# A change to a kernel

A Trainium2 kernel in raw Bass. Each change is traced through the code before it is run; then its result is given, and at the end why.

## The inputs

From the reference program:

~~~python
D_MODEL = 1024
BATCH = 1
SEQ = 1024
DEPTH = 2
N_A = DEPTH // 2
N_B = DEPTH - N_A
D_RNN = D_MODEL
LRU_BLOCK_W = 256
LRU_BLOCKS = D_RNN // LRU_BLOCK_W
CONV_W = 4
LRU_C = 8.0
N_HEADS = 16
HEAD_DIM = D_MODEL // N_HEADS
Q_BLOCK = 128
D_FF = ((8 * D_MODEL + 3 * 256 - 1) // (3 * 256)) * 256
EPS = 1e-6
kernel_name = "hawk_fox_yoco_hybrid"
_drawn_inputs = setup_inputs
def setup_inputs(seed: int = 0) -> dict:
    key = jax.random.key(seed)
    ks = jax.random.split(key, 20)
    f32 = jnp.float32
    nrm = lambda k, shape, fan_in: jax.random.normal(k, shape, f32) * (fan_in ** -0.5)
    gain = lambda k, shape: 1.0 + 0.01 * jax.random.normal(k, shape, f32)
    x = jax.random.normal(ks[0], (BATCH, SEQ, D_MODEL), f32)
    norm_mix = gain(ks[1], (DEPTH, D_MODEL))
    norm_ffn = gain(ks[2], (DEPTH, D_MODEL))
    w_ffn_in = nrm(ks[3], (DEPTH, D_MODEL, 2 * D_FF), D_MODEL)
    w_ffn_out = nrm(ks[4], (DEPTH, D_FF, D_MODEL), D_FF)
    w_rec_in = nrm(ks[5], (N_A, D_MODEL, 2 * D_RNN), D_MODEL)
    conv_w = nrm(ks[6], (N_A, CONV_W, D_RNN), CONV_W)
    conv_b = 0.01 * jax.random.normal(ks[7], (N_A, D_RNN), f32)
    w_lru_gates = nrm(ks[8], (N_A, LRU_BLOCKS, LRU_BLOCK_W, 2 * LRU_BLOCK_W), LRU_BLOCK_W)
    b_lru_gates = 0.01 * jax.random.normal(ks[9], (N_A, LRU_BLOCKS, 2 * LRU_BLOCK_W), f32)
    u = jax.random.uniform(ks[10], (N_A, D_RNN), f32, 0.9, 0.999)
    s = u ** (1.0 / LRU_C)
    lru_param = jnp.log(s) - jnp.log1p(-s)
    w_rec_out = nrm(ks[11], (N_A, D_RNN, D_MODEL), D_RNN)
    norm_kv = gain(ks[12], (D_MODEL,))
    w_kvf = nrm(ks[13], (D_MODEL, 2 * D_MODEL + N_HEADS), D_MODEL)
    b_forget = jnp.linspace(1.0, 5.0, N_HEADS, dtype=f32) + 0.1 * jax.random.normal(ks[14], (N_HEADS,), f32)
    w_q = nrm(ks[15], (N_B, D_MODEL, D_MODEL), D_MODEL)
    w_o = nrm(ks[16], (N_B, D_MODEL, D_MODEL), D_MODEL)
    norm_final = gain(ks[17], (D_MODEL,))
    return {"x": x, "norm_mix": norm_mix, "norm_ffn": norm_ffn, "w_ffn_in": w_ffn_in,
            "w_ffn_out": w_ffn_out, "w_rec_in": w_rec_in, "conv_w": conv_w, "conv_b": conv_b,
            "w_lru_gates": w_lru_gates, "b_lru_gates": b_lru_gates, "lru_param": lru_param,
            "w_rec_out": w_rec_out, "norm_kv": norm_kv, "w_kvf": w_kvf, "b_forget": b_forget,
            "w_q": w_q, "w_o": w_o, "norm_final": norm_final}
def setup_inputs(seed=0):
    import zlib
    import numpy as np
    out = dict(_drawn_inputs(seed))
    spreads = {}
    factors = {'norm_mix': 8.0,
     'norm_ffn': 17.058,
     'b_lru_gates': 8.0,
     'norm_kv': 101.22,
     'norm_final': 189.783,
     'conv_b': 3.266}
    for name, (base, spread) in spreads.items():
        noise = np.random.default_rng([zlib.crc32(name.encode()), seed]).standard_normal(out[name].shape)
        drawn = base * np.exp(spread * noise) if base else spread * noise
        out[name] = __import__('jax').numpy.asarray(drawn.astype(out[name].dtype))
    for name, factor in factors.items():
        out[name] = (out[name] * factor).astype(out[name].dtype)
    return out
~~~

## The kernel

This version passes the check below. Parts that the changes do not touch are left out, as marked.

~~~python
import concourse.bass as bass
from concourse import mybir
from contextlib import ExitStack
F32 = mybir.dt.float32
F32R = mybir.dt.float32r
BF16 = mybir.dt.bfloat16
ALU = mybir.AluOpType
ACT = mybir.ActivationFunctionType
AX = mybir.AxisListType
P = 128
BANK = 512
EPS = 1e-6
# ... lines 13 to 85 left out
def hawk_fox_yoco(nc, x, norm_mix, norm_ffn, w_ffn_in, w_ffn_out, w_rec_in, conv_w, conv_b,
                  w_lru_gates, b_lru_gates, lru_param, w_rec_out, norm_kv, w_kvf, b_forget,
                  w_q, w_o, norm_final, out):
    S, D = x.shape[1], x.shape[2]
    KT = D // P
# ... lines 91 to 96 left out
    PAIRS = HEADS * HD // P
# ... lines 98 to 141 left out
    with ExitStack() as life:
        def sb(name, shape, dt, at=life):
            return at.enter_context(nc.sbuf_tensor(name, shape, dt))
        def sem(name):
            return life.enter_context(nc.semaphore(name))
        resid = sb("resid", [P, KT, S], F32)
# ... lines 148 to 196 left out
            with ExitStack() as sums:
                t2_sum = sb("t2_sum", [P, 4, BANK], F32, sums)
            part_l["T4"] = sb("t4l", [P, 4, BANK], F32R, ffn0)
            part_h["B12"], part_l["B12"] = part_h["T4"], part_l["T3"]
            t_sum = [sb(f"t_sum{b}", [P, BANK], F32, ffn0) for b in range(2)]
            with ExitStack() as sq_end:
                sq_ffn0 = [sb(f"sq_ffn0_{b}", [P, S], F32, sq_end) for b in range(4)]
            gate_up = [[sb(f"{n}{b}", [P, S], F32, ffn0) for n in ("gate", "up")] for b in range(2)]
            with ExitStack() as sq_start:
                sq_rec = [sb(f"sq_rec{b}", [P, S], F32, sq_start) for b in range(4)]
            hh = sb("hh", [P, 2, S], F32R, ffn0)
            hl = sb("hl", [P, 2, S], F32R, ffn0)
            raw_ffn = [sb(f"raw_ffn{b}", [P, 2 * S], F32, ffn0) for b in range(2)]
        with ExitStack() as att:
            kh = sb("kh", [P, 2, S], F32R, att)
            kl = sb("kl", [P, 2, S], F32R, att)
            q_tmp = sb("q_tmp", [P, S], F32, att)
            xh = sb("xh", [P, KT, S], F32R, att)
            xl = sb("xl", [P, KT, S], F32R, att)
            raw_att, wh_att, wl_att = [], [], []
            for s in range(2):
                raw_att.append(sb(f"raw_att{s}", [P, 1024], F32, att))
                wh_att.append(sb(f"wh_att{s}", [P, 1024], F32R, att))
                wl_att.append(sb(f"wl_att{s}", [P, 1024], F32R, att))
            raw_f = sb("raw_f", [P, 1024], F32, att)
            wh_f = sb("wh_f", [P, 1024], F32R, att)
            wl_f = sb("wl_f", [P, 1024], F32R, att)
            qs = sb("qs", [P, 2, S], F32R, att)
            q2 = sb("q2", [P, 2, S], F32R, att)
            vs = sb("vs", [P, 2, QB, 2, HD], F32R, att)
            probs = [sb(f"probs{b}", [P, 2, S // (b + 1)], F32, att) for b in range(2)]
            pth = [sb(f"pth{b}", [P, BANK], F32R, att) for b in range(2)]
            ptl = [sb(f"ptl{b}", [P, BANK], F32R, att) for b in range(2)]
            kv_tmp = sb("kv_tmp", [P, S], F32, att)
            rinv = sb("rinv", [P, S], F32, att)
            o_low = [sb(f"o_low{b}", [HD, 2 * P], F32, att) for b in range(2)]
            nmax = sb("nmax", [P, 2 * QB], F32, att)
            rsum = sb("rsum", [P, 2 * QB], F32, att)
            rinv_rows = sb("rinv_rows", [2 * QB, P], F32, att)
        with ExitStack() as ffn1:
            with ExitStack() as att_end:
                sq_att = [sb(f"sq_att{b}", [P, S], F32, att_end) for b in range(2)]
            second_pair = [sb(f"{n}_second1", [P, S], F32, ffn1) for n in ("gate", "up")]
            raw_ffn1 = [sb("raw_ffn1_0", [P, 2 * S], F32, ffn1)]
            ring_h1 = [sb("ring_h1_0", [P, BANK], F32R, ffn1)]
            ring_l1 = [sb("ring_l1_0", [P, BANK], F32R, ffn1)]
            part_h1, part_l1 = {}, {}
            with ExitStack() as end:
                row_sq = [sb(f"row_sq{b}", [P, S], F32, end) for b in range(2)]
            for c in ("T1", "T2", "T3"):
                part_h1[c] = sb(f"{c.lower()}h1", [P, 4, BANK], F32R, ffn1)
                part_l1[c] = sb(f"{c.lower()}l1", [P, 4, BANK], F32R, ffn1)
            part_h1["T4"] = sb("t4h1", [P, 4, BANK], F32R, ffn1)
            with ExitStack() as sums:
                t2_sum1 = sb("t2_sum1", [P, 4, BANK], F32, sums)
            part_l1["T4"] = sb("t4l1", [P, 4, BANK], F32R, ffn1)
            first_pair = [sb(f"{n}_first1", [P, S], F32, ffn1) for n in ("gate", "up")]
            w_sum1 = [sb(f"w_sum1_{b}", [P, BANK], F32, ffn1) for b in range(2)]
            raw_ffn1.append(sb("raw_ffn1_1", [P, 2 * S], F32, ffn1))
            t_sum1 = [sb(f"t_sum1_{b}", [P, BANK], F32, ffn1) for b in range(2)]
            with ExitStack() as end:
                rows_alt = [sb(f"rows_alt{b}", [P, S], F32, end) for b in range(4)]
                gfinal = sb("gfinal", [P, D], F32, end)
            for c in ("B11", "B21", "B22"):
                part_h1[c] = sb(f"{c.lower()}h1", [P, 4, BANK], F32R, ffn1)
                part_l1[c] = sb(f"{c.lower()}l1", [P, 4, BANK], F32R, ffn1)
            with ExitStack() as plain:
                part_h1["B12"] = sb("b12h1", [P, 4, BANK], F32R, plain)
                part_l1["B12"] = sb("b12l1", [P, 4, BANK], F32R, plain)
            hh1 = sb("hh1", [P, 2, S], F32R, ffn1)
            hl1 = sb("hl1", [P, 2, S], F32R, ffn1)
            ring_h1 += [sb(f"ring_h1_{b}", [P, BANK], F32R, ffn1) for b in range(1, RING)]
            ring_l1 += [sb(f"ring_l1_{b}", [P, BANK], F32R, ffn1) for b in range(1, RING)]
        w_o_h, w_o_l = (part_h1["B21"][:, 2 * n:2 * n + 2, :].rearrange("p k n -> p (k n)") for n in range(2))
        raw += [None, kv_tmp, *raw_att, raw_f]
        wh += [None, w_o_h, *wh_att, wh_f]
        wl += [None, w_o_l, *wl_att, wl_f]
        ps = [life.enter_context(nc.psum_tensor(f"ps{s}", [P, S], F32)) for s in range(4)]
        t_ps = [ps[2][:, b * BANK:(b + 1) * BANK] for b in range(2)]
        o_ps = ps[3][:, 0:2 * P]
        f_ps = ps[3][:, BANK:2 * BANK]
        spill = nc.dram_tensor("spill", [KT, P, S], F32, kind="Internal").ap()
        rinv_dram = nc.dram_tensor("rinv_dram", [2, S], F32, kind="Internal").ap()
        vec_loaded = sem("vec_loaded")
        bforget_loaded = sem("bforget_loaded")
        x_loaded = [sem(f"x_loaded{c}") for c in range(X_PARTS)]
        loaded = [sem(f"loaded{s}") for s in range(9)]
        hi_ready = [sem(f"hi_ready{s}") for s in range(9)]
        lo_ready = [sem(f"lo_ready{s}") for s in range(9)]
        drained = [sem(f"drained{s}") for s in range(4)]
        const_ready = sem("const_ready")
        const_zero = sem("const_zero")
        vec_filled = sem("vec_filled")
        lru_step = sem("lru_step")
        xt_filled = sem("xt_filled")
        in_filled = sem("in_filled")
        gates_filled = sem("gates_filled")
        kq_filled = sem("kq_filled")
        v_filled = sem("v_filled")
        f_drained = sem("f_drained")
        out_filled = sem("out_filled")
        stat_filled = sem("stat_filled")
        xh_ready = sem("xh_ready")
        sq_ready = sem("sq_ready")
        sq_summed = sem("sq_summed")
        xl_ready = sem("xl_ready")
        rstd_ready = sem("rstd_ready")
        conv_step = sem("conv_step")
        conv_ready = sem("conv_ready")
        ch_ready = sem("ch_ready")
        cl_ready = sem("cl_ready")
        gelu_ready = sem("gelu_ready")
        lru_act = sem("lru_act")
        lru_dve = sem("lru_dve")
        y_ready = sem("y_ready")
        yh_ready = sem("yh_ready")
        yl_ready = sem("yl_ready")
        silu_ready = sem("silu_ready")
        h_ready = sem("h_ready")
        hh_ready = sem("hh_ready")
        hl_ready = sem("hl_ready")
        forget_filled = sem("forget_filled")
        forget_dve = sem("forget_dve")
        forget_act = sem("forget_act")
        c_ready = sem("c_ready")
        kl_zeroed = sem("kl_zeroed")
        ones_ready = sem("ones_ready")
        vt_filled = sem("vt_filled")
        s_filled = sem("s_filled")
        t_filled = sem("t_filled")
        o_filled = sem("o_filled")
        kh_ready = sem("kh_ready")
        kl_ready = sem("kl_ready")
        kdup_ready = sem("kdup_ready")
        q2_ready = sem("q2_ready")
        w_gained = sem("w_gained")
        qh_ready = sem("qh_ready")
        ql_ready = sem("ql_ready")
        vh_ready = sem("vh_ready")
        sel_ready = sem("sel_ready")
        nmax_ready = sem("nmax_ready")
        pth_ready = sem("pth_ready")
        ptl_ready = sem("ptl_ready")
        pt_used = sem("pt_used")
        o_low_ready = sem("o_low_ready")
        o_added = sem("o_added")
        o_scaled = sem("o_scaled")
        rsum_turned = sem("rsum_turned")
        rinv_stored = sem("rinv_stored")
        rinv_loaded = sem("rinv_loaded")
        spilled = sem("spilled")
        reloaded = [sem(f"reloaded{k}") for k in range(KT)]
        early_filled = sem("early_filled")
        oh_ready = sem("oh_ready")
        ol_ready = sem("ol_ready")
        gfinal_loaded = sem("gfinal_loaded")
        turned = sem("turned")
        token_rows_ready = sem("token_rows_ready")
        total_ready = sem("total_ready")
        token_root = sem("token_root")
        inv_ready = sem("inv_ready")
        final_ready = sem("final_ready")
        stored = [sem(f"stored{b}") for b in range(4)]
        F0 = FeedForward(0, "recE", ORDER["recE"], ["g2", "u2", "g1", "u1"],
                         [(c, k) for c in ("B21", "B11", "B22", "B12") for k in range(4)], 9)
        F1 = FeedForward(1, "attE", list(range(KT)), ["g1", "u1", "g2", "u2"],
# ... lines 363 to 387 left out
        def token_rows(b):
            return resid[:, :, b * P:(b + 1) * P]
# ... lines 390 to 536 left out
        def _(sp):
# ... lines 538 to 553 left out
            with sp.Fori(1, BLOCKS - 1) as b:
# ... lines 555 to 592 left out
            def load_groups(F):
# ... lines 594 to 599 left out
                with sp.Fori(1, (GROUPS - 1) // 2) as it:
                    for d in range(2):
                        load_group(F, (it, d))
# ... lines 603 to 610 left out
            for j, (kind, i) in enumerate((("K", 0), ("Q", 0), ("V", 0), ("K", 1), ("Q", 1))):
                if kind == "V":
                    for k in range(KT):
                        slot, n = tiles.use("ffn0E", k)
                        sp.wait_ge(drained[slot], n)
                        sp.dma_start(spill[k], resid[:, k, :]).then_inc(spilled, 16)
                load(pieces.use("attA", j), att_piece(kind, i))
            with sp.Fori(0, (PAIRS - 2) // 2) as it:
                for d in range(2):
                    for j, (kind, ahead) in enumerate((("V", 0), ("K", 1), ("Q", 1))):
                        load(pieces.use("attL", 3 * d + j, it), att_piece(kind, it * 2 + (1 + d + ahead)))
# ... lines 622 to 624 left out
            for k in range(PAIRS - 1):
                sp.wait_ge(ol_ready, 4 + k // 2 + 1)
                sp.dma_start(resid[:, k, :], spill[k]).then_inc(reloaded[k], 16)
# ... lines 628 to 631 left out
            sp.dma_start(resid[:, PAIRS - 1, :], spill[PAIRS - 1]).then_inc(reloaded[PAIRS - 1], 16)
# ... lines 633 to 638 left out
            for b in range(QB):
                sp.wait_ge(final_ready, b + 1)
                sp.dma_start(out[0, b * P:(b + 1) * P, :], rows_alt[b % 4][:, :]).then_inc(stored[b % 4], 16)
            for b in range(4):
                sp.wait_ge(stored[b], 16 * (QB // 4))
        @block.gpsimd
        def _(pool):
# ... lines 646 to 651 left out
            for m in (ident, identb):
                pool.affine_select(out=m[:, :], in_=m[:, :], compare_op=ALU.not_equal, fill=1.0, base=0,
                                   pattern=[[-1, P]], channel_multiplier=1)
            pool.affine_select(out=maskb[:, :], in_=maskb[:, :], compare_op=ALU.is_ge, fill=NEG, base=0,
                               pattern=[[-1, P]], channel_multiplier=1)
            pool.affine_select(out=negsel[:, :], in_=negsel[:, :], compare_op=ALU.not_equal, fill=-1.0, base=0,
                               pattern=[[-1, HEADS]], channel_multiplier=1).then_inc(const_zero, 1)
            pool.wait_ge(const_zero, 2)
            for n, base in enumerate((-32, -64, -96)):
                last = pool.affine_select(out=negsel[:, :], in_=negsel[:, :], compare_op=ALU.not_equal, fill=-1.0,
                                          base=base, pattern=[[-1, HEADS]], channel_multiplier=1)
                last.then_inc(const_ready if n == 2 else const_zero, 1)
                pool.wait_ge(const_ready if n == 2 else const_zero, 1 if n == 2 else 3 + n)
            def gain_piece(use, gain, n=P):
                slot, count = use
                pool.wait_ge(loaded[slot], count * 16)
                w = raw[slot][:, :].rearrange("p (k n) -> p k n", k=KT)[:, :, 0:n]
                g = vec[:, gain:gain + KT].unsqueeze(2).broadcast_to([P, KT, n])
                pool.tensor_tensor(w, w, g, ALU.mult).then_inc(w_gained, 1)
            def select(i):
                for j in range(2):
                    other = slice((1 - j) * HD, (2 - j) * HD)
                    pool.tensor_copy(q2[other, j, :], negsel[other, bass.ds(i * 2 + j, 1)].broadcast_to([HD, S])
                                     ).then_inc(sel_ready, 1)
                    pool.wait_ge(sel_ready, i * 2 + (j + 1))
            def scale_o(i):
                pool.wait_ge(rinv_loaded, i * 32 + 32)
                pool.wait_ge(o_added, i * UNITS + UNITS)
                o = resid[:, i, :] if isinstance(i, int) else resid[:, bass.ds(i, 1), :]
                r = rinv[:, :] if isinstance(i, int) else rinv[:, :].unsqueeze(1)
                pool.tensor_tensor(o, o, r, ALU.mult).then_inc(o_scaled, 1)
            def pool_pair(i, uses, next_k=None, with_p=True):
                pool.wait_ge(ql_ready, i * 2 + 2)
                if with_p:
                    gain_piece(uses["Q"], GAIN["Q"])
                if not (isinstance(i, int) and i == 0):
                    scale_o(i - 1)
                if with_p:
                    pool.wait_ge(o_added, i * UNITS + 4)
                    gain_piece(uses["nextV"], GAIN["V"])
                    if next_k is not None:
                        gain_piece(next_k, GAIN["K"])
                    pool.wait_ge(s_filled, i * (2 * QB) + 2 * QB)
                    pool.wait_ge(w_gained, GAINED["V"](i + 1) + (next_k is not None))
                    select(i + 1)
            def run_squares(seg):
                for k in range(1, KT):
                    pool.wait_ge(sq_ready, STAT[seg] * KT + k + 1)
                    if k > 1:
                        pool.wait_ge(sq_summed, SUMMED[seg] + k - 1)
                    pool.tensor_tensor(sq(seg, 0), sq(seg, 0), sq(seg, k), ALU.add).then_inc(sq_summed, 1)
            run_squares("start")
            slot, n = pieces.use("recE", 0)
            pool.wait_ge(loaded[slot], n * 16)
            pool.wait_ge(*REC_END[0])
            pool.tensor_copy(wh[slot][:, :], raw[slot][:, :]).then_inc(hi_ready[slot], 1)
            pool.wait_ge(hi_ready[slot], n)
            gain_piece(pieces.use("forget", 0), V_KV, HEADS)
            gain_piece(pieces.use("attA", 0), GAIN["K"])
            gain_piece(pieces.use("attA", 1), GAIN["Q"])
            gain_piece(pieces.use("attA", 2), GAIN["V"])
            pool.wait_ge(w_gained, GAINED["V"](0))
            pool.wait_ge(stat_filled, STAT["ffn0E"] + 1)
            pool.memset(ones_row, 1.0).then_inc(ones_ready, 1)
            pool.wait_ge(ones_ready, 1)
            select(0)
            gain_piece(att_uses(0)["K"], GAIN["K"])
            pool.wait_ge(w_gained, GAINED["K"](1))
            pool.wait_ge(forget_filled, 1)
            for j in range(2):
                pool.memset(kl[(1 - j) * HD:(2 - j) * HD, j, :].bitcast(F32), 0.0).then_inc(kl_zeroed, 1)
                pool.wait_ge(kl_zeroed, j + 1)
            pool_pair(0, att_uses(0), att_uses(None, 0, 0)["K"])
            with pool.Fori(0, (PAIRS - 2) // 2 - 1) as it:
                for d in range(2):
                    nxt = att_uses(None, it, 1) if d == 0 else att_uses(None, it + 1, 0)
                    pool_pair(it * 2 + (d + 1), att_uses(None, it, d), nxt["K"])
            last = (PAIRS - 2) // 2 - 1
            pool_pair(PAIRS - 3, att_uses(None, last, 0), att_uses(None, last, 1)["K"])
            pool_pair(PAIRS - 2, att_uses(None, last, 1))
            pool_pair(PAIRS - 1, att_uses(PAIRS - 1, None, 1), with_p=False)
            scale_o(PAIRS - 1)
            run_squares("attE")
        @block.tensor
        def _(pe):
            halves = [slice(0, BANK), slice(BANK, S)]
            def claim(use):
                slot, n = use
                pe.wait_ge(drained[slot], n - 1)
                return ps[slot]
            def term_product(acc, term, first, final):
                w_hi, w_lo, x_hi, x_lo = term
                for p, (w, v) in enumerate(((w_hi, x_hi), (w_hi, x_lo), (w_lo, x_hi))):
                    for h in halves:
                        last = pe.matmul(acc[:, h], w, v[:, h], start=(first and p == 0), stop=(final and p == 2))
                return last
            def split_product(acc, terms):
                last = None
                for k, term in enumerate(terms):
                    last = term_product(acc, term, k == 0, k == len(terms) - 1)
                return last
            def stationary(slot, k, n, width):
                at = k * width + n * P
                return wh[slot][:, at:at + P], wl[slot][:, at:at + P]
            def in_tile(piece, tile, x=(rxh, rxl)):
                slot, n = piece
                acc = claim(tile)
                pe.wait_ge(lo_ready[slot], n)
                split_product(acc, [(*stationary(slot, k, 0, P), x[0][:, k, :], x[1][:, k, :])
                                    for k in range(KT)]).then_inc(in_filled, 1)
            def out_tiles(piece, tile_uses, hi, lo):
                slot, n = piece
                for m, tile in enumerate(tile_uses):
                    acc = claim(tile)
                    if m == 0:
                        pe.wait_ge(lo_ready[slot], n)
                    split_product(acc, [(*stationary(slot, k, m, BANK), hi[:, k, :], lo[:, k, :])
                                        for k in range(2)]).then_inc(out_filled, 1)
            def run_stat(seg):
                claim(tiles.use(seg, 8))
                pe.wait_ge(sq_summed, SUMMED[seg] + RUN_SUMS)
                for h in halves:
                    last = pe.matmul(ps[tiles.use(seg, 8)[0]][:, h], ones[:, :], sq(seg, 0)[:, h],
                                     start=True, stop=True)
                last.then_inc(stat_filled, 1)
            def first_part(seg, piece, tile, k, filled=in_filled, amount=1):
                slot, n = piece
                if k == 0:
                    claim(tile)
                    pe.wait_ge(lo_ready[slot], n)
                pe.wait_ge(xl_ready, SPLITS[seg] * KT + k + 1)
                m = feature(seg, k)
                hi, lo = x_halves(seg)
                last = term_product(ps[tile[0]], (*stationary(slot, m, 0, P), hi[:, m, :], lo[:, m, :]),
                                    k == 0, k == KT - 1)
                if k == KT - 1:
                    last.then_inc(filled, amount)
            def out_and_stat(seg, tile_of, firsts):
                for m in range(KT):
                    tile_of(m)
                for k in range(KT + 1):
                    for lag, (piece, tile, filled, amount) in enumerate(firsts):
                        if 0 <= k - lag < KT:
                            first_part(seg, piece, tile, k - lag, filled, amount)
                    if k == (5 if seg == "ffn0E" else 4):
                        run_stat(seg)
            pe.wait_ge(const_ready, 1)
            def x_tile(m):
                if m % (KT // X_PARTS) == 0:
                    pe.wait_ge(x_loaded[m * X_PARTS // KT], 16)
                acc = claim(tiles.use("start", m))
                for b in range(QB):
                    last = pe.transpose(acc[:, b * P:(b + 1) * P], xin[:, b, m * P:(m + 1) * P], ident[:, :])
                last.then_inc(xt_filled, 1)
            def start_parts(k):
                for j in range(2):
                    first_part("start", pieces.use("recA", j), tiles.use("recA", j), k)
            x_tile(0)
            pe.wait_ge(vec_loaded, 16 * 7)
            claim(tiles.use("vec", 0))
            pe.transpose(ps[3][:, 0:V_ALL], vrow[:, :], ident[0:V_ALL, 0:V_ALL]).then_inc(vec_filled, 1)
            for m in range(1, KT):
                x_tile(m)
                if m >= 3:
                    start_parts(m - 3)
            for k in range(KT - 3, KT):
# ... lines 818 to 830 left out
            with pe.Fori(1, BLOCKS - 1) as b:
# ... lines 832 to 944 left out
            def ffn0():
# ... lines 946 to 950 left out
                with pe.Fori(1, (GROUPS - 1) // 2) as it:
                    for d in range(2):
                        group(F0, (it, d))
# ... lines 954 to 974 left out
            def ffn1():
# ... lines 976 to 980 left out
                with pe.Fori(1, (GROUPS - 3) // 2) as it:
                    for d in range(2):
                        group(F1, (it, d))
# ... lines 984 to 986 left out
            def turn_blocks(blocks):
                for b in blocks:
# ... lines 989 to 993 left out
                    for k in range(KT):
                        last = pe.transpose(acc[:, k * P:(k + 1) * P], resid[:, k, b * P:(b + 1) * P], ident[:, :])
# ... lines 996 to 1091 left out
                        elif is_first(i):
                            pe.wait_ge(f_drained, 2)
                        for k in range(KT):
                            projection_part(f_bank(step), uses["V"], half, k, v_filled)
                        f += 1
                        f_read = f_before(i) + f
                    elif step == "X":
                        acc = claim(vt_tile(i))
                        pe.wait_ge(f_drained, f_before(i) + 2)
                        for b in range(QB):
                            last = pe.transpose(acc[:, b * P:(b + 1) * P], kv_tmp[:, b * P:(b + 1) * P], ident[:, :])
                        last.then_inc(vt_filled, 1)
                    elif step == "R":
                        acc = claim(rsum_tile(i))
                        pe.transpose(acc[0:2 * QB, 0:P], rsum[:, :], ident[:, :]).then_inc(rsum_turned, 1)
                    elif step[0] == "S":
                        if u == -1 and m == 0:
                            head_ready(i, 0)
                            if is_first(i):
                                pe.wait_ge(c_ready, 2)
                        if m == 0 and u + 1 == RANGES:
                            head_ready(i, 1)
                        scores(i, u + 1, m)
                    elif step[0] == "T":
                        if (u, m) == (0, 0):
                            pe.wait_ge(f_drained, f_before(i) + 1)
                        transposes(i, u, m)
                    elif step[0] == "V":
                        if (u, m) == (0, 0):
                            pe.wait_ge(drained[vt_tile(i)[0]], vt_tile(i)[1])
                        values(i, u, m)
                    elif step == "p" and not with_p:
                        m, half = EARLY_PARTS[p // (PAIRS - 1)]
                        k = p % (PAIRS - 1)
                        slot, n = pieces.use("attE", m)
                        if k == 0:
                            pe.wait_ge(f_drained, f_read)
                            f += 1
                            f_read = f_before(i) + f
                            pe.wait_ge(lo_ready[slot], n)
                        pe.wait_ge(ol_ready, 4 * half + k // 2 + 1)
                        w_hi, w_lo = stationary(slot, k, 0, P)
                        for q, (w, v) in enumerate(((w_hi, xh), (w_hi, xl), (w_lo, xh))):
                            last = pe.matmul(f_ps, w, v[:, k, halves[half]], start=(k == 0 and q == 0),
                                             stop=(k == PAIRS - 2 and q == 2))
                        if k == PAIRS - 2:
                            last.then_inc(early_filled, 1)
                        p += 1
                    elif step == "p":
                        if p % KT == 0:
                            pe.wait_ge(f_drained, f_read)
                            f += 1
                            f_read = f_before(i) + f
                        projection_part(f_ps, uses["K" if p < 2 * KT else "Q"], p // KT % 2, p % KT)
                        p += 1
            def wo_part(acc, piece, k0, k1, start=0):
                slot, n = piece
                pe.wait_ge(lo_ready[slot], n)
                for k in range(k0, k1):
                    pe.wait_ge(ol_ready, O_SPLITS if k < PAIRS - 1 else O_SPLITS + 1)
                    w_hi, w_lo = stationary(slot, k, 0, P)
                    for p, (w, v) in enumerate(((w_hi, xh), (w_hi, xl), (w_lo, xh))):
                        for h in halves:
                            last = pe.matmul(acc[:, h], w, v[:, k, h], start=(k == start and p == 0),
                                             stop=(k == KT - 1 and p == 2))
                return last
            def wo_tile(m):
                piece, tile = pieces.use("attE", m), tiles.use("attE", m)
                if m == 0:
                    wo_part(claim(tiles.use("attE", 2)), pieces.use("attE", 2), 0, PAIRS - 1)
                if m == 2:
                    pe.wait_ge(f_drained, f_before(PAIRS - 1) + 2 + len(EARLY_PARTS))
                    wo_part(ps[tile[0]], piece, PAIRS - 1, PAIRS).then_inc(out_filled, 1)
                elif m < 2:
                    wo_part(claim(tile), piece, PAIRS - 1, PAIRS, PAIRS - 1).then_inc(out_filled, 1)
                else:
                    wo_part(claim(tile), piece, 0, PAIRS).then_inc(out_filled, 1)
            slot, n = tiles.use("ffn0E", 6)
            pe.wait_ge(drained[slot], n)
            for half in range(2):
                for k in range(KT):
                    projection_part(first_bank(1, half), pieces.use("attA", 1), half, k)
            pair(0, att_uses(0))
            with pe.Fori(0, (PAIRS - 2) // 2) as it:
                for d in range(2):
                    pair(it * 2 + (d + 1), att_uses(None, it, d))
            pair(PAIRS - 1, att_uses(PAIRS - 1, None, 1), with_p=False)
            ffn1()
        @block.scalar
        def _(act):
            def split_hi(use, free, gain=None, k0=0, k1=KT, scaled=None):
                slot, n = use
                if k0 == 0:
                    if scaled is None:
                        act.wait_ge(loaded[slot], n * 16)
                    else:
                        act.wait_ge(w_gained, scaled)
                    if free is not None:
                        act.wait_ge(*free)
                if gain is None:
                    act.activation(wh[slot][:, :], raw[slot][:, :], ACT.Copy).then_inc(hi_ready[slot], 1)
                    return
                for k in range(k0, k1):
                    last = act.activation(wh[slot][:, k * P:(k + 1) * P], raw[slot][:, k * P:(k + 1) * P],
                                          ACT.Copy, scale=vec[:, gain + k:gain + k + 1])
                if k1 == KT:
                    last.then_inc(hi_ready[slot], 1)
            def high_half(seg, k):
                slot, t = tiles.use(seg, k)
                act.wait_ge(drained[slot], t)
                m = feature(seg, k)
                xh = x_halves(seg)[0]
                if seg in X_GAIN:
                    g = X_GAIN[seg] + m
                    act.activation(xh[:, m, :], resid[:, m, :], ACT.Copy,
                                   scale=vec[:, g:g + 1]).then_inc(xh_ready, 1)
                else:
                    act.activation(xh[:, m, :], resid[:, m, :], ACT.Copy).then_inc(xh_ready, 1)
            def square(seg, k):
                m = feature(seg, k)
                if seg == "attE" and k >= 2:
                    act.wait_ge(sq_summed, SUMMED[seg] + k - 1)
                elif k >= 4:
                    act.wait_ge(sq_summed, SUMMED[seg] + k - 3)
                act.activation(sq(seg, k), resid[:, m, :], ACT.Square).then_inc(sq_ready, 1)
            def halves_of_resid(seg, k):
                high_half(seg, k)
                square(seg, k)
            def root(seg):
                slot, n = tiles.use(seg, 8)
                mean, total = mean_of(seg)
                act.wait_ge(stat_filled, STAT[seg] + 1)
                act.activation(mean, total, ACT.Ln, scale=1.0 / D, bias=EPS).then_inc(drained[slot], 1)
                act.wait_ge(drained[slot], n)
                act.activation(mean, mean, ACT.Exp, scale=-0.5).then_inc(rstd_ready, 1)
            for first, v in ((V_MIX, norm_mix.rearrange("l (k p) -> (l k) p", p=P)),
                             (V_FFN, norm_ffn.rearrange("l (k p) -> (l k) p", p=P)),
                             (V_KV, norm_kv.rearrange("(k p) -> k p", p=P)),
                             (V_CONVB, conv_b[0].rearrange("(k p) -> k p", p=P)),
                             (V_LRU, lru_param[0].rearrange("(k p) -> k p", p=P)),
                             (V_CONVW, conv_w[0].rearrange("t (k p) -> (t k) p", p=P)),
                             (V_GATEB, b_lru_gates[0].rearrange("b (m p) -> (b m) p", p=P))):
                act.dma_start(vrow[first:first + v.shape[0], :], v).then_inc(vec_loaded, 16)
            def turned_block(k):
                slot, _ = tiles.use("start", k)
                act.wait_ge(xt_filled, k + 1)
                act.activation(resid[:, k, :], ps[slot][:, :], ACT.Copy).then_inc(drained[slot], 1)
            split_hi(pieces.use("recA", 0), None)
            act.wait_ge(drained[3], 1)
            high_half("start", 0)
            turned_block(1)
            split_hi(pieces.use("recA", 1), None)
            high_half("start", 1)
            square("start", 0)
            square("start", 1)
            for k in range(2, KT):
                if k % 2 == 1:
                    turned_block(k)
                halves_of_resid("start", k)
            split_hi(pieces.use("recA", 2), None)
            act.wait_ge(lru_step, 1)
            act.activation(lru[:, 1, :], lru[:, 0, :], ACT.Exp).then_inc(lru_step, 1)
            act.wait_ge(lru_step, 3)
            act.activation(lru[:, 3, :], lru[:, 2, :], ACT.Ln).then_inc(lru_step, 1)
            split_hi(pieces.use("recA", 3), (in_filled, 1))
            root("start")
            def conv_high(b, t):
# ... lines 1259 to 1317 left out
            with act.Fori(1, BLOCKS - 2) as b:
# ... lines 1319 to 1389 left out
            def part_high(F, c, k):
                if c[0] == "B":
# ... lines 1392 to 1396 left out
                    act.activation(F.part_h[c][:, k, :], resid[:, m, half], ACT.Copy,
# ... lines 1398 to 1496 left out
            def groups(F):
                group(F, 1)
                group(F, 2)
                with act.Fori(1, (GROUPS - 3) // 2) as it:
                    for d in range(2):
                        group(F, (it, d))
# ... lines 1503 to 1573 left out
            def high_o(n):
# ... lines 1575 to 1577 left out
                act.activation(xh[:, ks, h], resid[:, ks, h], ACT.Copy).then_inc(oh_ready, 1)
# ... lines 1579 to 1647 left out
            for it in range((PAIRS - 2) // 2):
                for d in range(2):
                    pair(it * 2 + d + 1, att_uses(None, it, d))
            pair(PAIRS - 1, att_uses(PAIRS - 1, None, 1), with_p=False)
            act.wait_ge(o_scaled, PAIRS)
            act.activation(xh[:, PAIRS - 1, :], resid[:, PAIRS - 1, :], ACT.Copy).then_inc(oh_ready, 1)
# ... lines 1654 to 1675 left out
        def _(dve):
# ... lines 1677 to 1691 left out
            def low_half(seg, i):
# ... lines 1693 to 1695 left out
                if seg in X_GAIN:
                    g = X_GAIN[seg] + k
                    dve.scalar_tensor_tensor(out=xl[:, k, :], in0=resid[:, k, :], scalar=vec[:, g:g + 1],
                                             in1=xh[:, k, :].bitcast(F32), op0=ALU.mult,
                                             op1=ALU.subtract).then_inc(xl_ready, 1)
                else:
                    dve.tensor_tensor(xl[:, k, :], resid[:, k, :], xh[:, k, :].bitcast(F32),
# ... lines 1703 to 1709 left out
            def add_tile(tile, m, count):
                slot, _ = tile
                dve.wait_ge(out_filled, count)
                dve.tensor_tensor(resid[:, m, :], ps[slot][:, :], resid[:, m, :], ALU.add).then_inc(drained[slot], 1)
            for k in range(KT):
                if k % 2 == 0:
                    slot, _ = tiles.use("start", k)
                    dve.wait_ge(xt_filled, k + 1)
                    dve.tensor_copy(resid[:, k, :], ps[slot][:, :]).then_inc(drained[slot], 1)
# ... lines 1719 to 1738 left out
            lru_next(dve.tensor_scalar(lru[:, 2, :], lru[:, 1, :], 1.0, None, ALU.add), 2)
            lru_next(dve.tensor_scalar(lru[:, 4, :], lru[:, 2, :], -1.0, None, ALU.add))
            lru_next(dve.tensor_scalar(lru[:, 5, :], lru[:, 4, :], 0.0, None, ALU.is_equal))
            lru_next(dve.tensor_tensor(lru[:, 4, :], lru[:, 4, :], lru[:, 5, :], ALU.add))
# ... lines 1743 to 1746 left out
            lru_next(dve.tensor_tensor(lru[:, 3, :], lru[:, 3, :], lru[:, 5, :], ALU.add))
            lru_next(dve.tensor_scalar(lru[:, 2, :], lp, -1.0, 0.0, ALU.mult, ALU.max))
            lru_next(dve.tensor_tensor(lru[:, 3, :], lru[:, 3, :], lru[:, 2, :], ALU.add))
# ... lines 1750 to 1759 left out
            def conv(seg, b, t):
# ... lines 1761 to 1763 left out
                dve.tensor_scalar(acc[:, :], r[:, :], tap(0), vec[:, bass.ds(b * 2 + (V_CONVB + t), 1)],
                                  ALU.mult, ALU.add).then_inc(conv_step, 1)
                for k in range(1, TAPS):
                    dve.wait_ge(conv_step, b * (2 * (TAPS - 1)) + (t * (TAPS - 1) + k))
                    dve.scalar_tensor_tensor(out=acc[:, k:], in0=r[:, :S - k], scalar=tap(k), in1=acc[:, k:],
                                             op0=ALU.mult, op1=ALU.add).then_inc(
# ... lines 1770 to 1774 left out
            def lru_sum(t, at):
                dve.tensor_tensor(at[3][:, :], ch[:, t, :].bitcast(F32), cl[:, t, :].bitcast(F32),
                                  ALU.add).then_inc(lru_dve, 1)
# ... lines 1778 to 1782 left out
            def lru_output(b, t, at, done):
                dve.wait_ge(lru_act, b * 6 + (3 * t + 3))
                dve.scalar_tensor_tensor(out=at[1][:, :], in0=at[0][:, :], scalar=1.0, in1=at[1][:, :],
                                         op0=ALU.add, op1=ALU.mult).then_inc(lru_dve, 1)
# ... lines 1787 to 1789 left out
                dve.tensor_tensor_scan(at[2][:, :], at[0][:, :], at[1][:, :], 0.0,
                                       ALU.mult, ALU.add).then_inc(lru_dve, 1)
# ... lines 1792 to 1794 left out
            def lru_scan(seg, first, b, t, at=None):
# ... lines 1796 to 1798 left out
                dve.tensor_tensor(at[3][:, :], ch[:, t, :].bitcast(F32), cl[:, t, :].bitcast(F32),
                                  ALU.add).then_inc(lru_dve, 1)
# ... lines 1801 to 1805 left out
                dve.scalar_tensor_tensor(out=at[1][:, :], in0=at[0][:, :], scalar=1.0, in1=at[1][:, :],
                                         op0=ALU.add, op1=ALU.mult).then_inc(lru_dve, 1)
# ... lines 1808 to 1810 left out
                dve.tensor_tensor_scan(at[2][:, :], at[0][:, :], at[1][:, :], 0.0,
                                       ALU.mult, ALU.add).then_inc(lru_dve, 1)
# ... lines 1813 to 1832 left out
            def rec_body(b):
                def add(*which):
# ... lines 1835 to 1840 left out
                add(0)
                conv("recL", b, 0)
                add(1, 2)
                conv_low(b, 0)
                conv("recL", b, 1)
                add(3, 4)
                split_lo(pieces.use("recL", 5, b))
                add(5)
                conv_low(b, 1)
                add(6)
                split_lo(pieces.use("gates", 0, b))
                add(7)
# ... lines 1853 to 1864 left out
            with dve.Fori(1, BLOCKS - 2) as b:
# ... lines 1866 to 1929 left out
            def weight_sum(F, g, j, *which):
                b, count = pair_load(g, j)
                g1, g2, u1, u2 = (raw_block(F, b, n) for n in range(4))
                for n in which:
                    if n == 1:
# ... lines 1935 to 1938 left out
                        ins = dve.tensor_tensor(F.w_sum[0][:, :], u1, u2, ALU.add)
# ... lines 1940 to 1949 left out
            def join(F, g, j, what):
# ... lines 1951 to 1956 left out
                if what == "C11":
                    ins = dve.tensor_tensor(gate[:, 0:BANK], x, gate[:, 0:BANK], ALU.add)
                elif what == "C22":
                    ins = dve.tensor_tensor(up[:, BANK:S], w, up[:, BANK:S], ALU.add)
                elif what == "C12":
                    ins = dve.tensor_tensor(gate[:, BANK:S], y, gate[:, BANK:S], ALU.add)
# ... lines 1963 to 1995 left out
            def part_sum(F, c, k):
                r11, r12 = resid[:, k, 0:BANK], resid[:, k, BANK:S]
                r21, r22 = resid[:, KT // 2 + k, 0:BANK], resid[:, KT // 2 + k, BANK:S]
# ... lines 1999 to 2018 left out
            def part_low(F, c, k):
# ... lines 2020 to 2022 left out
                if c[0] == "B":
                    m = k if c[1] == "1" else KT // 2 + k
                    src = resid[:, m, 0:BANK] if c[2] == "1" else resid[:, m, BANK:S]
# ... lines 2026 to 2043 left out
            def sum_square(seg, k):
# ... lines 2045 to 2047 left out
                dve.tensor_tensor(sq(seg, 0), sq(seg, 0), sq(seg, k), ALU.add).then_inc(sq_summed, 1)
            def rec_to_ffn(F):
                def add(n):
# ... lines 2051 to 2053 left out
                add(0)
                for n in range(1, 5):
                    add(n)
                    part_low(F, "B21", n - 1)
                first_low(F, 2)
                for n in range(5, 8):
                    add(n)
# ... lines 2061 to 2170 left out
            def groups(F):
                group(F, 1)
                group(F, 2)
                with dve.Fori(1, (GROUPS - 3) // 2) as it:
                    for d in range(2):
                        group(F, (it, d))
# ... lines 2177 to 2268 left out
            chain(dve.tensor_scalar(z, z, bforget[:, 0:1], None, ALU.add))
# ... lines 2270 to 2272 left out
            chain(dve.tensor_scalar(one_e, e, 1.0, None, ALU.add))
            first_half_tile(0, 1)
            chain(dve.scalar_tensor_tensor(out=over, in0=one_e, scalar=-1.0, in1=e, op0=ALU.add, op1=ALU.subtract))
# ... lines 2276 to 2284 left out
            chain(dve.tensor_tensor_scan(e, ones_row, z, 0.0, ALU.mult, ALU.add))
# ... lines 2286 to 2293 left out
            def low_o(n):
                ks, h = o_part(n) if n < O_SPLITS else (PAIRS - 1, slice(0, S))
                dve.wait_ge(oh_ready, n + 1)
                dve.tensor_tensor(xl[:, ks, h], resid[:, ks, h], xh[:, ks, h].bitcast(F32),
                                  ALU.subtract).then_inc(ol_ready, 1)
            def pair(i, uses, with_p=True):
# ... lines 2300 to 2303 left out
                for u, step in pair_steps(with_p, is_first(i)):
# ... lines 2305 to 2330 left out
                    elif step == "O":
# ... lines 2332 to 2336 left out
                        if isinstance(i, int):
                            dve.tensor_tensor(resid[mine, i, c], o_ps[0:HD, :], o_low[v % 2][:, :],
                                              ALU.add).then_inc(o_added, 1)
                        else:
                            dve.tensor_tensor(resid[mine, bass.ds(i, 1), c], o_ps[0:HD, :].unsqueeze(1),
                                              o_low[v % 2][:, :].unsqueeze(1), ALU.add).then_inc(o_added, 1)
# ... lines 2343 to 2348 left out
                    elif step == "p" and not with_p:
                        p += 1
                        if p % (PAIRS - 1) == 0:
# ... lines 2352 to 2355 left out
                            dve.wait_ge(reloaded[m], 16)
                            dve.tensor_tensor(resid[:, m, h], f_ps, resid[:, m, h], ALU.add).then_inc(f_drained, 1)
# ... lines 2358 to 2373 left out
            with dve.Fori(0, (PAIRS - 2) // 2) as it:
                for d in range(2):
                    pair(it * 2 + (d + 1), att_uses(None, it, d))
# ... lines 2377 to 2381 left out
            for k in range(KT):
# ... lines 2383 to 2388 left out
                dve.wait_ge(reloaded[k], 16)
# ... lines 2390 to 2395 left out
            def add_rows(b):
# ... lines 2397 to 2399 left out
                dve.tensor_tensor(token_rows(b), by_block(ps[slot][:, :]), token_rows(b),
                                  ALU.add).then_inc(drained[slot], 1)
            def norm_rows(b):
# ... lines 2403 to 2405 left out
                if b >= 4:
                    dve.wait_ge(stored[b % 4], 16)
# ... lines 2408 to 2433 left out
~~~

## The check

Each version is built for the chip and then run in the instruction-level simulator with its race detector on. The run must end, and the outputs must be finite and agree with the reference within bounds. A version can fail by a data race, a semaphore race, a deadlock, NaN or inf, wrong values, a read of memory that it has not written, or a refusal by the build. The simulator fills memory that was never written with NaN and refuses most reads of bytes that still belong to an earlier tile. The race detector takes semaphore waits and drains, with what follows from them, as order. Queue order serves between TensorE's matmuls and transposes, except in the row-tile case below; on another engine it does not order a compute instruction's write after an earlier compute instruction's read, whatever the distance. It also counts as data races, when nothing orders them, two engines on one PSUM bank and 32-partition quadrant, reads included; two matmuls from different row tiles of one tiling mode into one bank and quadrant; and two Pool instructions in which different Q7 cores both read or both write the same 16 partitions, the cores being counted from each operand's start partition. A wait on an engine's compute instruction covers its earlier compute instructions. Most reads of SBUF or PSUM bytes last written under another tensor's name are refused, padding included.

## Change 1, to the kernel above

~~~diff
--- before.py
+++ after.py
@@ -277,6 +277,7 @@
         f_ps = ps[3][:, BANK:2 * BANK]
         spill = nc.dram_tensor("spill", [KT, P, S], F32, kind="Internal").ap()
         rinv_dram = nc.dram_tensor("rinv_dram", [2, S], F32, kind="Internal").ap()
+        acc_done = sem("acc_done")
         vec_loaded = sem("vec_loaded")
         bforget_loaded = sem("bforget_loaded")
         x_loaded = [sem(f"x_loaded{c}") for c in range(X_PARTS)]
@@ -732,6 +733,12 @@
             pool_pair(PAIRS - 1, att_uses(PAIRS - 1, None, 1), with_p=False)
             scale_o(PAIRS - 1)
             run_squares("attE")
+            for k in range(KT):
+                pool.wait_ge(reloaded[k], 16)
+            pool.wait_ge(stored[0], 16)
+            for k in range(KT):
+                pool.dma_start(spill[k], resid[:, k, :], accum_op=ALU.add).then_inc(acc_done, 16)
+            pool.wait_ge(acc_done, 16 * KT)
         @block.tensor
         def _(pe):
             halves = [slice(0, BANK), slice(BANK, S)]
~~~

### Trace

1. Hunks.
   - Hunk 1 adds one semaphore, `acc_done`.
   - Hunk 2 appends to the Pool queue after `run_squares("attE")`. It adds eight waits `reloaded[k] >= 16`, one wait `stored[0] >= 16`, eight accumulating DMAs from `resid[:, k, :]` into DRAM `spill[k]`, and a wait for `16 * KT` = 128.
   - No SBUF or PSUM allocation changes.

2. Is the new instruction legal? The transfer accumulates and is issued from Pool. The Trainium skill's DMA page ties accumulation to the software descriptor path on GpSimd, so the engine is right. Source and destination are both F32, so nothing is cast. `resid[:, k, :]` is [128, 1024] with partitions in dim 0, and `spill[k]` is [P, S]. The shapes match, each row is a contiguous 4096 bytes, and each destination element is named once. The operand is legal.

3. Does the accumulate meet earlier traffic on `spill`?
   - SP writes `spill[k]` with `.then_inc(spilled, 16)` and later reads it with `sp.dma_start(resid[:, k, :], spill[k]).then_inc(reloaded[k], 16)` for k = 0..6. Another line covers k = 7.
   - Each `reloaded[k]` receives one completion of 16, so `pool.wait_ge(reloaded[k], 16)` means that this read has landed.
   - The order of the store before the reload rests on omitted lines and is not changed.
   - The eight accumulates go to distinct k: 0, middle 3, last 7. None overlaps another, and `spill` holds written data.
   - The DRAM side closes.

4. Can different increments meet the `stored[0]` wait?
   - Blocks 0 and 4 both increment `stored[0]`, reaching 16 and then 32.
   - The store of block 4 is issued after `sp.wait_ge(final_ready, 5)`. DVE reaches that count only past `if b >= 4: dve.wait_ge(stored[b % 4], 16)`.
   - The second DMA therefore starts after the first has given its full 16. The threshold 16 belongs to block 0 alone, and partial counts do not mix.

5. Can `acc_done` mislead or hang? Eight DMAs give 8 × 16 = 128, and the only wait is for that total. Nothing waits at 16 or 32, so partial completions cannot satisfy a threshold early. Pool waits on SP completions, and no other printed engine waits on `acc_done`, so no cycle forms.

6. What orders the DMA's source reads?
   - Each DMA reads all 1024 columns of one `resid[:, k, :]`.
   - The last phase treats the same bytes as token blocks: `return resid[:, :, b * P:(b + 1) * P]`. Block b therefore takes 128 columns of every k.
   - DVE writes these blocks with `dve.tensor_tensor(token_rows(b), by_block(ps[slot][:, :]), token_rows(b), ALU.add).then_inc(drained[slot], 1)`.
   - For k = 0, the DMA touches columns 0..127 of block 0, 384..511 of block 3 and 896..1023 of block 7. The same holds for k = 3 and k = 7.

7. How far does `stored[0] >= 16` reach on DVE?
   - SP issues the first store after `sp.wait_ge(final_ready, 1)`. Pool's wait thus covers `norm_rows(0)` and DVE work before it, including `add_rows(0)`.
   - It says nothing about later DVE instructions. `final_ready` must reach 8 before all normalised rows are known, but Pool asks only for the first.
   - The waits on `reloaded[k]` date from the start of the attE sums, before the second feed-forward, and add nothing here.

8. Are the later adds behind `final_ready` 1?
   - The calls that arrange `add_rows` and `norm_rows` are in omitted lines 2408 to 2433, so their exact distance is not visible.
   - The structure points to interleaving. Eight full-width tiles go through four `ps` slots, `row_sq` has two buffers, `rows_alt` has four, and DVE waits for `stored` from b = 4.
   - If DVE runs a few adds ahead of `norm_rows(0)`, the adds of middle and last blocks still come after the first `final_ready`. The DMA read of block 7's columns then has no order against DVE's write.
   - Only a schedule with all eight adds before the first normalisation would close this.

9. Could a race there be excused by engine order? DMA and DVE are separate actors, and only semaphore waits and drains, with what follows from them, order them. No printed DVE line waits for `acc_done`, so the opposite order, read before write, is not provided either.

10. Weighing. The `spill` accesses, the semaphore counts and the operand forms hold. The outputs do not depend on the accumulated `spill`, so wrong values are not the first danger. The exposed access is the full-width read of `resid` after only block 0 has been stored. The forecast is a data race on `resid` between a Pool-issued DMA and a later `add_rows`, with the omitted call order as the remaining doubt.

Verdict before the run: it fails with a data race (chance of passing: 17 in 100).

### Result

The version failed with a data race.

~~~text
RaceCondition: Single-core race (core 0)
READ(resid) without proper synchronization with prior op WRITE(resid) which is DVE instruction #1889, but this READ is only synchronized with DVE instructions through #1888. The current op is SDMA packets on SWDGE queue 0 (qPoolDynamic) engines 0,1,2,3,4,5,6,7,8,9,10,11,12,13,14,15 (#0 on engine 0).
Prior Instruction I-16008 : DVE TensorTensor wait:S[drained3]>=108 out=[dt.float32@resid_set+384:[[8192, 128], [1024, 8], [1, 128]]] in=[dt.float32@ps0_set:[[1024, 128], [1, 1024]], dt.float32@resid_set+384:[[8192, 128], [1024, 8], [1, 128]]] op=AluOpType.add  update:S[drained0]++1
Current Instruction I-869 :  PL DMACopy wait:S[stored0]>=16 out=[dt.float32@spill_set:[[1024, 128], [1, 1024]]] in=[dt.float32@resid_set:[[8192, 128], [1, 1024]]] queue=qPoolDynamic mode=Copy oob_is_err=True cce_op=AluOpType.add single_packet=False ant_dge_precooked=False  update:S[acc_done]+=16
~~~

## Trying a fix

Steps 6 to 8 found it: DVE #1889, I-16008, writes `resid` at offset 384, block 3, while I-869 reads all of row k = 0. `stored[0] >= 16` orders DVE only through #1888. Pool needs every block's store; SP's final totals supply that.

~~~diff
--- before.py
+++ after.py
@@ -736,5 +736,6 @@
             for k in range(KT):
                 pool.wait_ge(reloaded[k], 16)
-            pool.wait_ge(stored[0], 16)
+            for b in range(4):
+                pool.wait_ge(stored[b], 16 * (QB // 4))
             for k in range(KT):
                 pool.dma_start(spill[k], resid[:, k, :], accum_op=ALU.add).then_inc(acc_done, 16)
~~~

Each `stored[b]` total of 32 needs both its stores, and the eight stores need `final_ready` 8, so every `add_rows` lies before the accumulates on the in-order DVE. The totals leave no partial count. No other printed engine waits on `acc_done`, so no cycle appears. What remains is an unseen access to `spill` before its reload, likely ordered by the omitted lines, or a late write to `resid` outside the printed lines. Chance of passing: 91 in 100.

The patched version passed the check.

The run confirms that waiting for all eight stores removes the race; the patched version was not run on a chip. The patch cures the fault and keeps all eight accumulates, but gives up their overlap with the output stores. "Pool needs every block's store" is too strong: Pool needs the last `add_rows`, and `final_ready` at 8 would likely do. That every `add_rows` precedes those stores rests on left-out calls. No other printed place shows the slip.

## Why change 1 failed

The rule comes from the check: only semaphore waits and drains, with what follows from them, order the DMA's read and DVE's write, and a count reached at the first block's store covers no DVE instruction behind the one that raised `final_ready` to 1. Before the change, no printed Pool line read `resid` this late.

On a chip the order would be equally open, so `spill` could sum old or new columns. No printed line other than the accumulates themselves reads `spill` after the reloads, and the DMA does not write `resid`. The output is therefore likely unharmed (not run).

The trace in hindsight. The forecast was right. Step 7 decided it, and step 6 had already listed columns 384..511 of block 3, the pair reported.

Step 8 rested on the omitted call order and said so. The result settles that doubt: the add of block 3 comes after the covered work, so not all eight adds precede the first normalisation. Step 7 also takes for granted that DVE's `norm_rows` raises `final_ready`, a line left out; the reported coverage agrees. The legality of the accumulating DMA in step 2 and the counts in step 5 are supported by the patched version, which kept all eight transfers and passed.

When a DMA is added that reads a buffer, compare its full extent with every write to those bytes, and check that waits or drains, with what follows from them, order each pair: for a write by another engine, as here, either the awaited count covers the write, or the write waits for the DMA. Here the first block's store covers only work before that block was finished.
